# A change to a kernel

A Trainium2 kernel in raw Bass. Each change is traced through the code before it is run; then its result is given, and at the end why.

## The inputs

From the reference program:

~~~python
D_MODEL = 1024
BATCH = 1
SEQ = 512
DEPTH = 2
CHUNK = 64
N_MIXERS = 2
POOL_WINDOWS = (2, 4, 8, 16)
N_POOL_GROUPS = len(POOL_WINDOWS)
POOL_GROUP_DIM = D_MODEL // N_POOL_GROUPS
CONV_WIDTH = 3
D_FF = ((8 * D_MODEL // 3 + 255) // 256) * 256
N_SUB = 3
N_MOD = 3
RMS_EPS = 1e-6
N_POOL_LAYERS = (DEPTH + 1) // 2
N_CONV_LAYERS = DEPTH // 2
DEPTH_2 = 1
D_MIX = D_MODEL
SB_HEADS = 8
SB_HEAD_DIM = 64
D_SB = SB_HEADS * SB_HEAD_DIM
D_RG = D_MIX - D_SB
RG_BLOCKS = 8
RG_BLOCK_DIM = D_RG // RG_BLOCKS
CONV_WIDTH_2 = 4
RG_C = 8.0
D_IN_PROJ = 3 * D_SB + 2 * D_RG
Q_BLOCK = 128
PEER_HEADS = 8
PEER_N_KEYS = 128
PEER_N_EXPERTS = PEER_N_KEYS * PEER_N_KEYS
PEER_D_KEY = 256
PEER_HALF = PEER_D_KEY // 2
PEER_TOPK = 16
TOKEN_CHUNK = 128
EPS = 1e-6
_drawn_inputs = setup_inputs
def setup_inputs(seed=0):
    out = dict(first_inputs(seed))
    for name, value in second_inputs(seed + 1).items():
        if name != "x":
            out[name + "_2"] = value
    return out
def setup_inputs(seed=0):
    import zlib
    import numpy as np
    out = dict(_drawn_inputs(seed))
    spreads = {}
    factors = {'q_norm_2': 5.19,
     'k_norm_2': 5.398,
     'rg_b_a_2': 32.041,
     'rg_b_x_2': 8.0,
     'out_norm_sb_2': 9.241,
     'out_norm_rg_2': 9.088,
     'norm_ffn_2': 9.897}
    for name, (base, spread) in spreads.items():
        noise = np.random.default_rng([zlib.crc32(name.encode()), seed]).standard_normal(out[name].shape)
        drawn = base * np.exp(spread * noise) if base else spread * noise
        out[name] = __import__('jax').numpy.asarray(drawn.astype(out[name].dtype))
    for name, factor in factors.items():
        out[name] = (out[name] * factor).astype(out[name].dtype)
    return out
~~~

## The kernel

This version passes the check below. Parts that the changes do not touch are left out, as marked.

~~~python
import concourse.bass as bass
from concourse import mybir
import numpy as np
F32 = mybir.dt.float32
F32R = mybir.dt.float32r
BF16 = mybir.dt.bfloat16
U32 = mybir.dt.uint32
ALU = mybir.AluOpType
ACT = mybir.ActivationFunctionType
AXX = mybir.AxisListType.X
P = 128
T = 512
# ... lines 13 to 18 left out
LOOK = 3
SEG = {}
_at = 0
for _name, _n in (("ffn0_in", 2 * FT), ("ffn0_out", FT), ("pool", 2),
                  ("ffn1_in", 2 * FT), ("ffn1_out", FT),
                  ("ffn2_in", 2 * FT), ("ffn2_out", FT),
                  ("conv_in", 24), ("conv_out", 8),
                  ("ffn3_in", 2 * FT), ("ffn3_out", FT),
                  ("qk", 8), ("xr", 4), ("gr", 4), ("gates", 1), ("v", 4), ("mix_out", 8),
                  ("query", 16), ("up", 128), ("down", 128)):
    SEG[_name] = (_at, _n)
    _at += _n
NORM_TILES = (8, 8, 8, 8, 8, 8, 8, 8, 0, 0, 8)
ALL_NORMS = (0, 1, 2, 3, 4, 5, 6, 7, 10)
SQ_NORMS = (0, 1, 2, 3, 4, 5, 6, 10)
SPLIT_NORMS = (0, 2, 3, 4, 5, 7, 10)
XS_NORMS = (1, 2, 3, 4, 5, 7, 8, 10)
DEFERRED = (2, 3, 4, 5, 7, 8, 10)
OUT_ORDER = (4, 5, 6, 7, 0, 1, 2, 3)
OUT_AT = {1: 4, 3: 5, 5: 6, 7: 7, 12: 0, 17: 1}
LAG = 4
Z_BANK = (2, 3, 0, 1, 6)
V_BANK = (0, 1, 6, 7)
ZN = len(Z_BANK)
MEAN_COPY_AT = 10
RG_BANK = (2, 3, 6, 5)
SB_BANK = (0, 1, 4, 7)
DECAY_STEPS = 21
CORNER = {4: 0, 8: 4, 16: 12}
BAND = P + 16
N_GROUPS = _at
SMALL = {}
_at = 0
for _name, _n in (("ada_b", 18 * KT), ("norm_g", 6 * KT), ("pool_scale", KT),
                  ("conv_w", 3 * KT), ("final_g", KT), ("zero", KT), ("eps", 1), ("eps_sq", 1)):
    SMALL[_name] = _at
    _at += _n
N_SMALL = _at
SMALL2 = {}
_at = 0
for _name, _n in (("norm_mix", KT), ("q_gain", 1), ("k_gain", 1), ("conv_w2", 16), ("conv_b2", 4),
                  ("b_a", 4), ("b_x", 4), ("lam", 4), ("out_gain", KT), ("norm_ffn", KT),
                  ("zero2", KT), ("eps2", 1)):
    SMALL2[_name] = _at
    _at += _n
N_SMALL2 = _at
HEADS = 8
QK_BANK = (4, 5, 2, 3, 4, 5, 0, 1)
XR_BANK = (2, 3, 4, 5)
QUERY_BANK = (4, 5, 0, 1)
GR_BANK = (0, 1, 6, 7)
CT = 4
N_PLAIN = 5
BLK, MASK, MEAN_H, IDENT, IOTA = range(N_PLAIN)
TRI, ONES, IDENT_R, FAR = range(4)
AB_COLS = 768
AB_OFF = {1: (0, 384), 3: (384, 512), 2: (512, 768)}
PH = 8
HP = 2 * PH
NK = 128
TOP = 16
# ... lines 80 to 85 stand in the diff
TD = DT * P
LEADS = (16, 8, 8, 8)
GAPS = (16, 16, 8)
LEAD_AT = [sum(LEADS[:tt]) for tt in range(TT + 1)]
CHUNK_AT = [LEAD_AT[TT] + CHUNKS * j + sum(GAPS[:j]) for j in range(DT)]
assert CHUNK_AT[-1] + CHUNKS + GAPS[-1] == NK and all(n % 4 == 0 for n in LEADS + GAPS + (CHUNKS,))
PICKS = PH * TOP
PAIRS = ((0, 1, 16), (1, 4, 8), (4, 16, 4))
PAIR_AT = (0, 16, 40, 88)
NPAIR = PAIR_AT[-1]
RING = 4
LOWEST = -3.0e38
PIECE = 16
PIECES = NK // PIECE
UNITS = []
for _h in range(0, HEADS, 2):
    UNITS += [("outer", ((_h, 1, 0), (_h, 3, 384))), ("outer", ((_h + 1, 1, 0), (_h + 1, 3, 384))),
              ("middle", ((_h, 2, 0), (_h + 1, 2, 256))),
              ("whole", ((_h, 0, 0),)), ("whole", ((_h + 1, 0, 0),))]
PAIR = 5
LAST_OF_HEAD = {_h: PAIR * (_h // 2) + 3 + _h % 2 for _h in range(HEADS)}
TAKE_AT = {LAST_OF_HEAD[_h] + LAG + 2: _h for _h in range(HEADS)}
def lows_for(u):
    return PAIR * (u // PAIR) + max(u % PAIR, 2) + 1
def at(c, i, m):
    return c if i is None else i * m + c
def tiles_before(norms, n):
    return sum(NORM_TILES[m] for m in norms if m < n)
def scaled_before(n):
    return KT * XS_NORMS.index(n)
def build(nc, stream, ada, c_rows, smalls, consts, bands_in, smalls2, consts2, keys, u_rows, xin, out):
    KB = 1024
    def place(name, kib, shape, dt):
        return nc.alloc_sbuf_tensor_at(name, shape, dt, offset=base + int(kib * KB))
    base = (nc.sbuf_base + 63) // 64 * 64
    raw = place("raw", 0, [P, R, GB, P], F32)
    whi = place("whi", 16, [P, R, GB, P], F32R)
    wlo = place("wlo", 32, [P, R, GB, P], F32R)
    x = place("x", 48, [P, KT, T], F32)
    hhi = place("hhi", 64, [P, KT, T], F32R)
    hlo = place("hlo", 80, [P, KT, T], F32R)
    small = place("small", 96, [P, N_SMALL], F32)
    mod = place("mod", 97.25, [P, 18 * KT], F32)
    coef = place("coef", 97.875, [P, 2, 6 * KT], F32)
    ada_dot = place("ada_dot", 98.5, [P, KT], F32)
    one_col = place("one_col", 98.625, [P, 1], F32)
    corner_lo = place("corner_lo", 98.75, [P, 32], F32R)
    tok_std = place("tok_std", 98.9375, [P, 2 * TT], F32)
    tok_rstd = place("tok_rstd", 98.96875, [P, 2 * TT], F32)
    mean_d = place("mean_d", 99, [P, P], F32)
    uhi = place("uhi", 99.5, [P, FT, T], F32R)
    ulo = place("ulo", 143.5, [P, FT, T], F32R)
    silu = place("silu", 187.5, [P, 2, T], F32)
    u32 = place("u32", 191.5, [P, 2, T], F32)
    ada_raw = place("ada_raw", 195.5, [P, 2, D], F32)
    cond_row = place("cond_row", 203.5, [P, D], F32)
    first_raw = place("first_raw", 123.5, [P, KT, 2, D], F32)
# ... lines 143 to 197 left out
    r_gate = place("r_gate", 188.25, [P, CT, T], F32)
    i_gate = place("i_gate", 140, [P, CT, T], F32)
    a_dec = place("a_dec", 148, [P, CT, T], F32)
    tanh_a = place("tanh_a", 156, [P, CT, T], F32)
    qn = place("qn", 132, [P, 2, T], F32)
    cx = place("cx", 136, [P, 2, T], F32)
    sp = place("sp", 164, [P, 2, T], F32)
    ab_hi = [place(f"ab_hi{a}", at_kb, [P, 2, AB_COLS], F32R) for a, at_kb in enumerate((80, 88))]
    ab_lo = [place(f"ab_lo{a}", at_kb, [P, 2, AB_COLS], F32R) for a, at_kb in enumerate((168, 174))]
    whole_hi = place("whole_hi", 180, [P, 2, T], F32R)
    whole_lo = place("whole_lo", 184, [P, 2, T], F32R)
    w32 = place("w32", 188, [P, 2, T], F32)
    w_hi = place("w_hi", 192, [P, 2, T], F32R)
    w_lo = place("w_lo", 196, [P, 2, T], F32R)
    round_raw = place("round_raw", 195.5, [P, 4 * P], F32)
    small2 = place("small2", 202.5, [P, N_SMALL2], F32)
    decay = place("decay", 203, [P, 8, CT], F32)
    sq_plain = place("sq_plain", 203.25, [P, N_PLAIN, P], F32)
    sq_round = place("sq_round", 205.75, [P, 4, P], F32R)
    key32 = place("key32", 140, [P, HP, NK], F32)
    qt32 = place("qt32", 148, [P, 2, T], F32)
    top_v = place("top_v", 156, [P, PH, 2, TT, TOP], F32)
    top_i = place("top_i", 160, [P, PH, 2, TT, TOP], U32)
    top_b = place("top_b", 112, [P, PH, 2, TT, TOP], BF16)
    rest1 = place("rest1", 178, [P, TT, NK], F32)
    cand = place("cand", 122, [P, PH, NPAIR], F32)
    rest2 = place("rest2", 130, [P, PH, NPAIR], F32)
    is_pos = place("is_pos", 138, [P, PH, TOP, TOP], BF16)
    prod = place("prod", 142, [P, PH, TOP, TOP], BF16)
    best_v = place("best_v", 190, [P, PH, TOP], F32)
    best_p = place("best_p", 190.5, [P, PH, TOP], U32)
    pos_u = place("pos_u", 191, [P, 2, PH, TOP], U32)
    pos_f = place("pos_f", 125, [P, 2, PH, TOP], F32)
    row_step = place("row_step", 160, [P, PH, TT, TOP], BF16)
    row_at = place("row_at", 161, [P, TOP], BF16)
    pos_b = place("pos_b", 192, [P, 2, PH, TOP], BF16)
    below = place("below", 192.5, [P, PH, TOP], F32)
    expo = place("expo", 193, [P, PH, TOP], F32)
    esum = place("esum", 193.5, [P, 2, PH], F32)
    chosen = place("chosen", 194, [P, 3, PH * TOP], F32)
    iota_b = place("iota_b", 202, [P, P], BF16)
    hot_n = place("hot_n", 177, [P, 2, TC, P], F32)
    hot_m = place("hot_m", 185, [P, 2, TC, P], BF16)
    hot_w = place("hot_w", 189, [P, 2, TC, P], F32)
    pick = place("pick", 197, [P, 2, TD], BF16)
    pick_w = place("pick_w", 198.5, [P, TD], F32)
    row_v = place("row_v", 195.5, [P, PICKS], F32)
    gain0 = place("gain0", 200, [P, PICKS], F32)
    act_w = place("act_w", 200.5, [P, PICKS], F32)
    cell_u = place("cell_u", 201, [P, PICKS], U32)
    cell_v = place("cell_v", 201.5, [P, PICKS], U32)
    h_row = place("h_row", 172, [P, D], F32)
    dots = place("dots", 176, [P, PICKS], F32)
    gel = place("gel", 176.5, [P, PICKS], F32)
    ring = place("ring", 48, [P, RING, D], F32)
    spread = place("spread", 100, [P, NK, P], F32)
    g_ring = place("g_ring", 177, [P, 4, TD - P], F32)
# ... lines 255 to 261 stand in the diff
    expert_acts = nc.dram_tensor("expert_acts", (NK, P, TD), F32).ap()
    x_kept = nc.dram_tensor("x_kept", (P, KT, T), F32).ap()
    v_rows = stream.rearrange("c p g n -> (c p) (g n)")
    psum = [nc.alloc_psum_tensor(f"bank{b}", [P, T], F32) for b in range(8)]
    sems = {}
    def sem(name):
        if name not in sems:
            sems[name] = nc.alloc_semaphore(name)
        return sems[name]
    const_landed = sem("const_landed")
    raw_landed = [sem(f"raw_landed{s}") for s in range(R)]
    hi_ready = sem("hi_ready")
    lo_ready = sem("lo_ready")
    pe_groups = sem("pe_groups")
    x_ready = sem("x_ready")
    sq_ready = sem("sq_ready")
    sq_used = sem("sq_used")
    ms_ready = sem("ms_ready")
    std_ready = sem("std_ready")
    rstd_ready = sem("rstd_ready")
    xs_hi_ready = sem("xs_hi_ready")
    xs_ready = sem("xs_ready")
    shift_hi_ready = sem("shift_hi_ready")
    shifts_ready = sem("shifts_ready")
    shift_turned = sem("shift_turned")
    pair_scaled = sem("pair_scaled")
    pool_banks = sem("pool_banks")
    out_sq_ready = sem("out_sq_ready")
    out_sq_used = sem("out_sq_used")
    out_std_ready = sem("out_std_ready")
    mix_step = sem("mix_step")
    xn_ready = sem("xn_ready")
    hhi_ready = sem("hhi_ready")
    h_ready = sem("h_ready")
    silu_ready = sem("silu_ready")
    u_mul = sem("u_mul")
    uhi_ready = sem("uhi_ready")
    u_ready = sem("u_ready")
    cond_ready = sem("cond_ready")
    setup_done = sem("setup_done")
    cond_landed = sem("cond_landed")
    ada_landed = [sem(f"ada_landed{s}") for s in range(2)]
    first_landed = [sem(f"first_landed{k}") for k in range(KT)]
    ada_used = sem("ada_used")
    mod_ready = sem("mod_ready")
    coef_ready = sem("coef_ready")
    gate_ready = sem("gate_ready")
    bank_done = sem("bank_done")
    bands_hi = sem("bands_hi")
    wide_copied = sem("wide_copied")
    pool_z = sem("pool_z")
    pool_hi = sem("pool_hi")
    pool_ready = sem("pool_ready")
    pool_mixed = sem("pool_mixed")
    cgate_ready = sem("cgate_ready")
    cu_ready = sem("cu_ready")
    cv_step = sem("cv_step")
# ... lines 319 to 376 left out
    acts_stored = [sem(f"acts_stored{s}") for s in range(4)]
# ... lines 378 to 384 left out
    x_landed = sem("x_landed")
# ... lines 386 to 390 left out
    ring_used = sem("ring_used")
    gel_ready = sem("gel_ready")
# ... lines 393 to 416 left out
    assert FT == BODY * BODIES + 2 and ADA_AT[0] + BODIES == LATE and ADA_AT[1] + BODIES == ADA_AT[2] and ADA_AT[2] + BODIES == 18
    SUB_NORM = {0: 0, 1: 2, 2: 3, 3: 5}
    n_groups = N_GROUPS
    with nc.Block() as block:
        @block.sync
        def _(sp):
# ... lines 423 to 435 left out
            with sp.Fori(0, n) as i:
# ... lines 437 to 440 left out
            sp.wait_ge(ring_used, 2 * PICKS)
# ... lines 442 to 448 left out
        def _(pool):
# ... lines 450 to 454 left out
            def lo_range(first, last):
                n = (last - first) // R
                with pool.Fori(0, n) as i:
# ... lines 458 to 471 left out
            def gather(q):
                rows, cell = (u_rows, cell_u) if q < PICKS else (v_rows, cell_v)
                if q >= RING:
                    pool.wait_ge(ring_used, q - RING + 1)
                c = q % PICKS
# ... lines 477 to 480 left out
            for q in range(2 * PICKS):
                gather(q)
        @block.scalar
        def _(act):
# ... lines 485 to 529 left out
            def ffn(q):
# ... lines 531 to 553 left out
                with act.Fori(0, BODIES - 1) as i:
# ... lines 555 to 568 left out
                for half in range(2):
# ... lines 570 to 580 left out
                    with act.Fori(0, 2) as i:
# ... lines 582 to 698 left out
            for c in range(CT):
# ... lines 700 to 703 left out
                act.activation(gelu_out[:, c, :], psum[GR_BANK[c]][:, :], ACT.Gelu_apprx_tanh).then_inc(gelu_ready, 1)
# ... lines 705 to 783 left out
            act.dma_start(x_kept, x[:, :, :]).then_inc(x_stored, 16)
# ... lines 785 to 800 left out
            def store_acts(m, i):
                act.wait_ge(gelu_done, at(m + 1, i, 4))
                dst = expert_acts[m] if i is None else expert_acts[bass.ds(i * 4 + m, 1)].rearrange("a n t -> (a n) t")
                act.dma_start(dst, act_out[:, m % 4, :]).then_inc(acts_stored[m % 4], 16)
            def column(m, i, first=True):
# ... lines 806 to 808 left out
                if m >= 4:
                    act.wait_ge(acts_stored[m % 4], at(16 * (m // 4), i, 16))
                act.activation(act_out[:, m % 4, :], psum[4 + m % 4][:, 0:TD], ACT.Gelu_apprx_tanh).then_inc(gelu_done, 1)
                if m:
                    store_acts(m - 1, i)
            def columns_run(m0, n):
# ... lines 815 to 818 left out
                with act.Fori(0, n // 4) as i:
# ... lines 820 to 831 left out
                for half in range(2):
                    k = TC * (c % CHUNKS) + 4 * half
                    act.activation(spread[:, :, k:k + 4],
                                   psum[2 * (c % 2) + half][:, :].rearrange("p (m t) -> p m t", t=4), ACT.Copy).then_inc(spread_ready, 1)
            for tt in range(TT):
                columns_run(LEAD_AT[tt], LEADS[tt] - 4)
                act.wait_ge(below_ready, tt + 1)
                act.activation(expo[:, :, :], below[:, :, :], ACT.Exp).then_inc(exp_ready, 1)
                columns_run(LEAD_AT[tt + 1] - 4, 4)
            weigh(0)
            for j in range(DT):
                for k in range(CHUNKS):
                    c = CHUNKS * j + k
                    hi(up + CHUNK_AT[j] + k + LOOK)
                    if k == 1 and j:
                        act.wait_ge(spilled, 16 * PIECES * j)
                    if k:
                        take_rows(c - 1)
                    if k + 1 < CHUNKS:
                        weigh(c + 1)
                    column(CHUNK_AT[j] + k, None, False)
                take_rows(CHUNKS * j + CHUNKS - 1)
                act.wait_ge(spread_ready, 2 * CHUNKS * (j + 1))
                for k in range(GAPS[j] - 4 * (j == DT - 1)):
                    for p in (2 * k, 2 * k + 1):
                        if j < DT - 1 and p < PIECES:
                            rows = slice(PIECE * p, PIECE * p + PIECE)
                            act.dma_start(expert_weights[j][:, rows, :], spread[:, rows, :]).then_inc(spilled, 16)
                    if j < DT - 1 and k == GAPS[j] - 1:
                        weigh(CHUNKS * (j + 1))
                    column(CHUNK_AT[j] + CHUNKS + k, None)
            down = SEG["down"][0]
            def load_column(m, i):
                s = m % 4
                if m >= 4:
                    act.wait_ge(we_mul, at(m - 3, i, 4))
                if i is None:
                    g, a = expert_weights[:, :, m, :].rearrange("a n t -> n a t"), expert_acts[m]
                else:
                    g = expert_weights[:, :, bass.ds(i * 4 + m, 1), :].rearrange("a n m t -> n a (m t)")
                    a = expert_acts[bass.ds(i * 4 + m, 1)].rearrange("a n t -> (a n) t")
                act.dma_start(g_ring[:, s, :].rearrange("p (a t) -> p a t", a=DT - 1), g).then_inc(g_landed[s], 16)
                act.dma_start(act_in[:, s, :], a).then_inc(a_landed[s], 16)
            def out_step(m, i=None):
                if m >= AHEAD:
                    hi(down + m, i, 4)
                if m + 3 < NK:
                    load_column(m + 3, i)
                act.wait_ge(we_mul, at(m + 1, i, 4))
                if m >= WSLOTS:
                    act.wait_ge(pe_groups, at(down + m - WSLOTS + 1, i, 4))
                act.activation(we[m % WSLOTS][:, 0, :], we32[:, m % 2, :], ACT.Copy).then_inc(we_hi_ready, 1)
            for k in range(4):
                act.wait_ge(acts_stored[k], 16 * 3)
            for m in range(3):
                load_column(m, None)
            for k in range(4):
# ... lines 889 to 907 stand in the diff
            for tt in range(1, TT):
                act.wait_ge(y_sums, tt)
                act.activation(y[:, tt, T:D], psum[2 * tt + 1][:, :], ACT.Copy).then_inc(y_right, 1)
        @block.vector
        def _(dve):
            def ada_units(c, n, i=None, m=0):
                for u in range(c, c + n):
                    if u % KT == 0 and u >= 3 * KT:
                        dve.wait_ge(mod_ready, at(u // KT, i, m // KT))
                    dve.wait_ge(ada_landed[u % 2], at(16 * (u // 2 + 1 - KT), i, 8 * m))
                    dve.tensor_tensor_reduce(ada_raw[:, u % 2, :], ada_raw[:, u % 2, :], cond_row[:, :], 1.0, 0.0, ALU.mult, ALU.add,
                                             ada_dot[:, u % KT:u % KT + 1]).then_inc(ada_used, 1)
            def ada_finish(it, i=None, m=0):
                dve.wait_ge(ada_used, at(KT * (it + 1), i, KT * m))
                cols = mod[:, it * KT:(it + 1) * KT] if i is None else mod[:, bass.ds(i * KT + it * KT, KT)]
                bias = S("ada_b", it * KT, KT) if i is None else small[:, bass.ds(i * KT + (SMALL["ada_b"] + it * KT), KT)]
                dve.tensor_tensor(cols, ada_dot[:, :], bias, ALU.add).then_inc(mod_ready, 1)
            def scales(n):
                dve.wait_ge(mod_ready, 3 * n + 2)
                dve.scalar_tensor_tensor(coef[:, 0, n * KT:(n + 1) * KT], mod[:, (3 * n + 1) * KT:(3 * n + 2) * KT], 1.0,
                                         S("norm_g", n * KT, KT), ALU.add, ALU.mult).then_inc(coef_ready, 1)
                dve.wait_ge(coef_ready, n + 1)
            def gates(n, factor):
                dve.wait_ge(mod_ready, 3 * n + 3)
                dst, gate = coef[:, 1, n * KT:(n + 1) * KT], mod[:, (3 * n + 2) * KT:(3 * n + 3) * KT]
                if isinstance(factor, float):
                    dve.tensor_scalar(dst, gate, factor, None, ALU.mult).then_inc(gate_ready, 1)
                else:
                    dve.tensor_tensor(dst, gate, factor, ALU.mult).then_inc(gate_ready, 1)
                dve.wait_ge(gate_ready, n + 1)
            def add_square(n, k):
                s0 = tiles_before(SQ_NORMS, n)
                dve.wait_ge(sq_ready, s0 + k + 1)
                if k:
                    dve.wait_ge(sq_used, s0 + k)
                    dve.tensor_tensor(sqsum[:, :], sqsum[:, :], sq[:, k % 2, :], ALU.add).then_inc(sq_used, 1)
                else:
                    dve.tensor_copy(sqsum[:, :], sq[:, 0, :]).then_inc(sq_used, 1)
            def add_weighted(k):
                s0 = tiles_before(SQ_NORMS, 6)
                dve.wait_ge(sq_ready, s0 + k + 1)
                if k:
                    dve.wait_ge(sq_used, s0 + k)
                    dve.scalar_tensor_tensor(sqsum_g[:, :], sq[:, k % 2, :], gain_sq[:, k:k + 1], sqsum_g[:, :], ALU.mult, ALU.add)
                else:
                    dve.tensor_scalar(sqsum_g[:, :], sq[:, 0, :], gain_sq[:, 0:1], None, ALU.mult)
            def inverse_root(n):
                dve.wait_ge(std_ready, ALL_NORMS.index(n) + 1)
                dve.reciprocal(rstd[:, :], std[:, :]).then_inc(rstd_ready, 1)
                dve.wait_ge(rstd_ready, ALL_NORMS.index(n) + 1)
            def split_shift(n):
                shift = mod[:, 3 * n * KT:(3 * n + 1) * KT]
                dve.tensor_copy(shifts[:, :, 0], shift).then_inc(shift_hi_ready, 1)
                dve.wait_ge(shift_hi_ready, DEFERRED.index(n) + 1)
                dve.tensor_tensor(shifts[:, :, 1], shift, shifts[:, :, 0].bitcast(F32), ALU.subtract).then_inc(shifts_ready, 1)
            def scaled_low(n, k):
                dve.wait_ge(xs_hi_ready, scaled_before(n) + k + 1)
# ... lines 965 to 994 left out
            def decays():
# ... lines 996 to 1013 left out
                assert dstep[0] == DECAY_STEPS
            def ffn(q):
# ... lines 1016 to 1049 left out
                with dve.Fori(0, BODIES - 1) as i:
# ... lines 1051 to 1272 left out
            for u, (kind, parts) in enumerate(UNITS):
# ... lines 1274 to 1314 left out
            for r, half in enumerate((1, 0)):
# ... lines 1316 to 1347 left out
            def best_keys(t):
# ... lines 1349 to 1364 left out
                assert tops[0] == 5 * TT * (t + 1)
# ... lines 1366 to 1381 left out
            for z, (a0, a1, n) in enumerate(PAIRS):
# ... lines 1383 to 1388 left out
            cursor = [up + LOOK + LEAD_AT[TT], 0]
            def low(n=1):
                for c in range(cursor[0], cursor[0] + n):
                    lo(c)
                cursor[0] += n
            def dot(n=1):
                for q in range(cursor[1], cursor[1] + n):
                    dve.wait_ge(ring_landed[q % RING], 16 * (q // RING + 1))
                    dve.tensor_tensor_reduce(ring[:, q % RING, :], ring[:, q % RING, :], h_row[:, :], 1.0, 0.0, ALU.mult, ALU.add,
                                             dots[:, q:q + 1]).then_inc(ring_used, 1)
                cursor[1] += n
# ... lines 1400 to 1409 left out
            def best_pairs(tt):
                grid = [P, PH, TOP, TOP]
                seld()
                for z, (a0, a1, n) in enumerate(PAIRS):
# ... lines 1414 to 1464 left out
                    return
                sel(ins)
                sel(dve.scalar_tensor_tensor(cell_u[:, :], chosen[:, 0, :], float(NK), chosen[:, 1, :], ALU.mult, ALU.add))
                sel(dve.tensor_scalar(row_v[:, :], chosen[:, 1, :], float(P), float(P * SEG["down"][0]), ALU.mult, ALU.add))
                seld()
                dve.tensor_tensor(cell_v[:, :], row_v[:, :], chosen[:, 0, :], ALU.add).then_inc(cells_ready, 1)
            for tt in range(TT):
                best_pairs(tt)
            take_turned(TT - 2)
            dve.wait_ge(lo_ready, up + LOOK + LEAD_AT[TT])
            dve.wait_ge(h_row_ready, 2)
            def rows(c):
                s = c % 2
                if c >= 2:
                    dve.wait_ge(hot_used, c - 1)
                def numbers(n):
                    return iota_b[:, :].unsqueeze(1).to_broadcast([P, n, P])
                dve.tensor_tensor(hot_m[:, s, :, :], numbers(TC), hot_column(pick[:, 1, :], c, TC), ALU.is_equal).then_inc(hot_mark, 1)
                dve.tensor_tensor(hot_n[:, s, :, :], numbers(TC), hot_column(pick[:, 0, :], c, TC), ALU.is_equal).then_inc(hot_ready, 1)
            rows(0)
            for j in range(DT):
                for k in range(CHUNKS):
                    if k + 1 < CHUNKS:
                        rows(CHUNKS * j + k + 1)
                    low()
                    dot(2 - (k % 4 == 3))
                for k in range(GAPS[j] - 4 * (j == DT - 1)):
                    if j < DT - 1 and k == GAPS[j] - 2:
                        rows(CHUNKS * (j + 1))
                    low()
                    if j == DT - 1:
                        dot(2 - (k % 4 == 3))
                    elif k >= GAPS[j] - 8:
                        dot(2 - (k % 8 == 3) - (k % 8 == 7))
            down = SEG["down"][0]
            def out_step(m):
                dve.wait_ge(g_landed[m % 4], 16 * (m // 4 + 1))
                dve.wait_ge(a_landed[m % 4], 16 * (m // 4 + 1))
                if m >= 2:
                    dve.wait_ge(we_ready, m - 1)
                dve.tensor_tensor(we32[:, m % 2, 0:TD - P], act_in[:, m % 4, 0:TD - P], g_ring[:, m % 4, :], ALU.mult)
                dve.tensor_tensor(we32[:, m % 2, TD - P:TD], act_in[:, m % 4, TD - P:TD], spread[:, m, :], ALU.mult).then_inc(we_mul, 1)
                if m >= AHEAD:
                    low()
                dve.wait_ge(we_hi_ready, m + 1)
                dve.tensor_tensor(we[m % WSLOTS][:, 1, :], we32[:, m % 2, :], we[m % WSLOTS][:, 0, :].bitcast(F32),
                                  ALU.subtract).then_inc(we_ready, 1)
            def add_row(n=1):
                for q in range(cursor[1], cursor[1] + n):
                    c = q - PICKS
                    dve.wait_ge(ring_landed[q % RING], 16 * (q // RING + 1))
                    dve.wait_ge(ring_used, q)
                    dve.scalar_tensor_tensor(y[:, 0, :], ring[:, q % RING, :], act_w[:, c:c + 1], y[:, 0, :],
                                             ALU.mult, ALU.add).then_inc(ring_used, 1)
                cursor[1] += n
            dve.wait_ge(spread_ready, 2 * DT * CHUNKS)
            for k in range(4):
# ... lines 1522 to 1539 stand in the diff
                dve.tensor_copy(y[:, tt, 0:T], psum[2 * tt][:, :]).then_inc(y_left, 1)
        @block.tensor
        def _(pe):
            def three(bank, s, b, rhi, rlo, start, stop, last=None):
                pe.matmul(bank, whi[:, s, b, :], rhi, start=start, stop=False)
                pe.matmul(bank, whi[:, s, b, :], rlo, start=False, stop=False)
                return pe.matmul(bank, wlo[:, s, b, :], rhi, start=False, stop=stop)
            def row_group(bank, c, i=None, m=0, hi=None, lo=None, first=None, ready=h_ready):
                hi = hhi if hi is None else hi
                lo = hlo if lo is None else lo
                pe.wait_ge(lo_ready, at(c + 1, i, m))
                for k in range(GB):
                    if first is not None:
                        pe.wait_ge(ready, first + k + 1)
                    mm = three(bank, c % R, k, hi[:, k, :], lo[:, k, :], k == 0, k == GB - 1)
                mm.then_inc(pe_groups, 1)
            def first_pair(banks, c, first):
                pe.wait_ge(lo_ready, c + 2)
                for k in range(GB):
                    pe.wait_ge(hhi_ready, first + k + 1)
                    for g in range(2):
                        s = (c + g) % R
                        pe.matmul(banks[g][:, :], whi[:, s, k, :], hhi[:, k, :], start=k == 0, stop=False)
                        pe.matmul(banks[g][:, :], wlo[:, s, k, :], hhi[:, k, :], start=False, stop=False)
                for k in range(GB):
                    pe.wait_ge(h_ready, first + k + 1)
                    for g in range(2):
                        mm = pe.matmul(banks[g][:, :], whi[:, (c + g) % R, k, :], hlo[:, k, :], start=False, stop=k == GB - 1)
                        if k == GB - 1:
                            mm.then_inc(pe_groups, 1)
            def keep_busy(count):
                for _ in range(count):
                    pe.matmul(psum[6][:, 0:N_SMALL], mean_d[:, :], small[:, :], start=True, stop=True)
            def deferred_pair(n, banks, c):
                def shift_column(g, k, first=False, last=False):
                    s = (c + g) % R
                    out = psum[6][:, 2 * g:2 * g + 2]
                    pe.matmul(out, whi[:, s, k, :], shifts[:, k, :], start=first, stop=False, skip_group_check=True)
                    return pe.matmul(out, wlo[:, s, k, :], shifts[:, k, :], start=False, stop=last, skip_group_check=True)
                shifted = n < 6
                pe.wait_ge(lo_ready, c + 2)
                pe.wait_ge(x_ready, KT * (min(n, 8) - 1 - (n == 7)) + (7 if n in (5, 10) else 4))
                if shifted:
                    pe.wait_ge(shifts_ready, DEFERRED.index(n) + 1)
                for k in range(GB):
                    pe.wait_ge(xs_hi_ready, scaled_before(n) + k + 1)
                    for g in range(2):
                        s = (c + g) % R
                        pe.matmul(banks[g][:, :], whi[:, s, k, :], xs_hi[n][:, k, :], start=k == 0, stop=False)
                        pe.matmul(banks[g][:, :], wlo[:, s, k, :], xs_hi[n][:, k, :], start=False, stop=False)
                    if shifted:
                        shift_column(0, k, first=k == 0)
                    if k == 4:
                        mean_square(6 if n == 7 else n)
                        if n == 7:
                            pe.matmul(psum[6][:, :], mean_d[:, :], sqsum_g[:, :], start=True, stop=True).then_inc(ms_ready, 1)
                for k in range(GB):
                    pe.wait_ge(xs_ready, scaled_before(n) + k + 1)
# ... lines 1598 to 1606 left out
            def ffn(q, h_first):
# ... lines 1608 to 1621 left out
                with pe.Fori(0, BODIES - 1) as i:
# ... lines 1623 to 1643 left out
                for half in range(2):
# ... lines 1645 to 1647 left out
                    with pe.Fori(0, 2) as i:
# ... lines 1649 to 1777 left out
            def scores(u):
# ... lines 1779 to 1783 left out
                for p, (h, i, off) in enumerate(UNITS[u][1]):
# ... lines 1785 to 1817 left out
            def weighted(u):
# ... lines 1819 to 1822 left out
                for p, (h, i, off) in enumerate(parts):
# ... lines 1824 to 1924 left out
            def column(m, i):
# ... lines 1926 to 1929 left out
                row_group(psum[4 + m % 4][:, 0:TD], up + m, i, 4, hi=hhi[:, :, P:T], lo=hlo[:, :, P:T])
            def columns_run(m0, n):
                if m0 == 0:
                    for m in range(4):
                        column(m, None)
                        if m < 3:
                            keyed_scores(HP - 3 + m)
                    m0, n = 4, n - 4
                with pe.Fori(0, n // 4) as i:
                    for m in range(m0, m0 + 4):
                        column(m, i)
            def sums(c):
                s = c % 2
                pe.wait_ge(hot_ready, c + 1)
                pe.wait_ge(weights_ready, c + 1)
                if c >= 2:
                    pe.wait_ge(spread_ready, 2 * (c - 1))
                for k in range(TC):
                    out = psum[2 * s + k // 4][:, :].rearrange("p (m t) -> p t m", t=4)[:, k % 4, :]
                    mm = pe.matmul(out, hot_n[:, s, k, :], hot_w[:, s, k, :], start=True, stop=True)
                mm.then_inc(hot_used, 1)
            for tt in range(TT):
                columns_run(LEAD_AT[tt], LEADS[tt])
                if tt == 0:
                    continue
                pe.wait_ge(chosen_ready, tt)
                if tt >= 2:
                    pe.wait_ge(pick_step, 2 * (tt - 1))
                for part in range(3):
                    mm = pe.matmul(psum[0][:, part * P:(part + 1) * P], chosen[:, part, :], sq_plain[:, IDENT, :], start=True, stop=True)
                mm.then_inc(turned, 1)
            for j in range(DT):
                for k in range(CHUNKS):
                    column(CHUNK_AT[j] + k, None)
                    sums(CHUNKS * j + k)
                columns_run(CHUNK_AT[j] + CHUNKS, GAPS[j])
            down = SEG["down"][0]
            def turn_x(tt):
                for k in range(KT):
                    mm = pe.matmul(psum[2 * tt + k // 4][:, (k % 4) * P:(k % 4 + 1) * P], x_back[:, k, tt * P:(tt + 1) * P],
                                   sq_plain[:, IDENT, :], start=tt == 0 and k % 4 == 0, stop=tt == 0 and k % 4 == 3, skip_group_check=True)
                if tt == 0:
                    mm.then_inc(x_turned, 1)
            def out_rows(m, i=None):
                c = down + m
                pe.wait_ge(lo_ready, at(c + 1, i, 4))
                pe.wait_ge(we_ready, at(m + 1, i, 4))
                last = m == NK - 1
                for tt in range(1, TT):
                    if m == 0 and tt == 2:
                        pe.wait_ge(gelu_done, NK)
                    toks = slice((tt - 1) * P, tt * P)
                    for half in range(2):
                        rh, rl = (w[:, c % R, 4 * half:4 * half + 4, :].rearrange("p b n -> p (b n)") for w in (whi, wlo))
                        bank = psum[2 * tt + half][:, :]
                        pe.matmul(bank, we[m % WSLOTS][:, 0, toks], rh, start=m == 0, stop=False, skip_group_check=True)
                        pe.matmul(bank, we[m % WSLOTS][:, 1, toks], rh, start=False, stop=False, skip_group_check=True)
                        mm = pe.matmul(bank, we[m % WSLOTS][:, 0, toks], rl, start=False, stop=last, skip_group_check=True)
                    if last:
                        mm.then_inc(y_sums, 1)
# ... lines 1990 to 2002 stand in the diff
def columns(v):
    return np.ascontiguousarray(np.asarray(v).reshape(-1, P).T)
def rows_as_groups(w):
    w = np.asarray(w)
    n = w.shape[1] // P
    return w.reshape(KT, P, n, P).transpose(2, 1, 0, 3)
def layout(x, c, ada_w, ada_b, norm_g, ffn_w_in, ffn_w_out, pool_w, pool_scale, conv_w_in, conv_w, conv_w_out, final_g,
           norm_mix_2, w_in_2, q_norm_2, k_norm_2, conv_w_2, conv_b_2, rg_w_a_2, rg_b_a_2, rg_w_x_2, rg_b_x_2, rg_lambda_2,
           out_norm_sb_2, out_norm_rg_2, w_out_2, norm_ffn_2, peer_w_query_2, peer_sub_keys_2, peer_u_2, peer_v_2):
    A = np.asarray
    parts = []
    def ffn(l, s):
        g = rows_as_groups(A(ffn_w_in)[l, s])
        parts.append(np.stack([g[:FT], g[FT:]], 1).reshape(2 * FT, P, GB, P))
        w = A(ffn_w_out)[l, s].reshape(FT // 2, 2, P, 2, 4, P)
        parts.append(w.transpose(3, 0, 2, 1, 4, 5).reshape(FT, P, GB, P))
    ffn(0, 0)
    pw = A(pool_w)[0].reshape(2, 2, 2, P, 2, P)
    parts.append(pw.transpose(0, 3, 1, 2, 4, 5).reshape(2, P, GB, P))
    ffn(0, 1)
    ffn(1, 0)
    g = rows_as_groups(A(conv_w_in)[0])
    parts.append(np.stack([g[8:16], g[16:24], g[0:8]], 1).reshape(24, P, GB, P))
    parts.append(rows_as_groups(A(conv_w_out)[0]))
    ffn(1, 1)
    g = rows_as_groups(A(w_in_2)[0])
    parts.append(g[0:8])
    parts.append(g[12:16])
    parts.append(g[16:20])
    gates = np.zeros((1, P, GB, P), np.float32)
    for b in range(8):
        for part, w in enumerate((rg_w_a_2, rg_w_x_2)):
            r = slice(64 * (b % 2), 64 * (b % 2) + 64)
            gates[0, r, 2 * (b // 2) + part, r] = A(w)[0, b]
    parts.append(gates)
    v = A(w_in_2)[0][:, 1024:1536].reshape(4, 2, P, 4, P)
    parts.append(v.transpose(0, 2, 1, 3, 4).reshape(4, P, GB, P))
    parts.append(rows_as_groups(A(w_out_2)[0]))
    parts.append(rows_as_groups(A(peer_w_query_2)[0].reshape(D, HP * P)))
    u = A(peer_u_2)[0].reshape(NK, NK, KT, P).transpose(1, 3, 2, 0)
    v = A(peer_v_2)[0].reshape(NK, NK, KT, P).transpose(1, 0, 2, 3)
    parts.append(u)
    parts.append(v)
    sub_keys = np.ascontiguousarray(A(peer_sub_keys_2)[0].reshape(HP, NK, P).transpose(2, 0, 1))
    stream = np.concatenate(parts)
    ada = np.ascontiguousarray(A(ada_w).transpose(0, 2, 1)).reshape(18 * KT, P, D)
    c_rows = np.tile(A(c).reshape(1, D), (P, 1))
    smalls = np.concatenate([columns(A(ada_b)), columns(A(norm_g)), columns(A(pool_scale)), columns(A(conv_w)),
                             columns(A(final_g)), np.zeros((P, KT), np.float32), np.full((P, 1), 1e-6, np.float32), np.full((P, 1), 1e-12, np.float32)], 1)
    consts = np.full((P, P), 1 / D, np.float32)
    row, col = np.arange(P)[:, None], np.arange(BAND)[None, :]
    bands_in = np.zeros((P, 4, 2, BAND))
    for g, w in enumerate((2, 4, 8, 16)):
        inside = (row <= col) & (col < row + w)
        bands_in[:, g, 0] = inside / np.minimum(col + 1, w) - (row == col)
        bands_in[:, g, 1] = inside / w - (row == col)
    bands_in = bands_in.reshape(P, 4, 2 * BAND).astype(np.float32)
# ... lines 2060 to 2084 left out
~~~

## The check

Each version is built for the chip and then run in the instruction-level simulator with its race detector on. The run must end, and the outputs must be finite and agree with the reference within bounds. A version can fail by a data race, a semaphore race, a deadlock, NaN or inf, wrong values, a read of memory that it has not written, or a refusal by the build. The simulator fills memory that was never written with NaN and refuses most reads of bytes that still belong to an earlier tile.

## Change 1, to the kernel above

~~~diff
--- before.py
+++ after.py
@@ -80,6 +80,7 @@
 TT = T // P
 TC = 8
 AHEAD = 3
+ROWS_AT = 12
 WSLOTS = 4
 CHUNKS = P // TC
 DT = TT - 1
@@ -255,7 +256,7 @@
     act_out = place("act_out", 164, [P, 4, TD], F32)
     act_in = place("act_in", 181, [P, 4, TD], F32)
     we32 = place("we32", 187, [P, 2, TD], F32)
-    we = [place(f"we{s}", at_kb, [P, 2, TD], F32R) for s, at_kb in enumerate((190, 193, 196, 172))]
+    we = [place(f"we{s}", at_kb, [P, 2, TD], F32R) for s, at_kb in enumerate((190, 193, 196, 164))]
     x_back = place("x_back", 64, [P, KT, T], F32)
     y = place("y", 80, [P, TT, D], F32)
     expert_weights = nc.dram_tensor("expert_weights", (DT - 1, P, NK, P), F32).ap()
@@ -889,19 +890,22 @@
                 column(NK - 4 + k, None)
                 if k:
                     out_step(k - 1)
-            act.dma_start(x_back[:, :, :], x_kept).then_inc(x_landed, 16)
             store_acts(NK - 1, None)
-            act.wait_ge(ring_used, PICKS)
-            act.activation(gel[:, :], dots[:, :], ACT.Gelu_apprx_tanh).then_inc(gel_ready, 1)
-            for m in range(3, 8):
+            for k in range(2):
+                act.wait_ge(acts_stored[k], 16 * NK // 4)
+            for m in range(3, ROWS_AT):
+                if m == 8:
+                    act.dma_start(x_back[:, :, :], x_kept).then_inc(x_landed, 16)
+                    act.wait_ge(ring_used, PICKS)
+                    act.activation(gel[:, :], dots[:, :], ACT.Gelu_apprx_tanh).then_inc(gel_ready, 1)
                 out_step(m)
-            for k in range(4):
+            for k in range(2, 4):
                 act.wait_ge(acts_stored[k], 16 * NK // 4)
             act.wait_ge(x_turned, 1)
             for half in range(2):
                 act.activation(y[:, 0, half * T:(half + 1) * T], psum[half][:, :], ACT.Copy).then_inc(y0_ready, 1)
-            with act.Fori(0, (NK - 12) // 4) as i:
-                for m in range(8, 12):
+            with act.Fori(0, (NK - ROWS_AT - 4) // 4) as i:
+                for m in range(ROWS_AT, ROWS_AT + 4):
                     out_step(m, i)
             for m in range(NK - 4, NK):
                 out_step(m)
@@ -1522,18 +1526,20 @@
                 low()
                 if k:
                     out_step(k - 1)
-                dot(2 + (k == 3))
-            assert cursor == [down + AHEAD, PICKS]
-            out_step(3)
+                dot()
+            for m in range(3, 8):
+                out_step(m)
+                dot()
+            assert cursor == [down + 8, PICKS]
+            for m in range(8, ROWS_AT):
+                out_step(m)
             dve.wait_ge(gel_ready, 1)
             dve.tensor_tensor(act_w[:, :], gel[:, :], gain0[:, :], ALU.mult).then_inc(act_w_ready, 1)
-            for m in range(4, 8):
-                out_step(m)
             dve.wait_ge(y0_ready, 2)
             dve.wait_ge(act_w_ready, 1)
-            for m in range(8, NK):
+            for m in range(ROWS_AT, NK):
                 out_step(m)
-                add_row(1 + (m % 15 == 8))
+                add_row(1 + (m % 10 == 2))
             assert cursor == [n_groups, 2 * PICKS]
             for tt in range(1, TT):
                 dve.wait_ge(y_sums, tt)
@@ -1990,13 +1996,14 @@
                 if not last:
                     mm.then_inc(pe_groups, 1)
             pe.wait_ge(spread_ready, 2 * DT * CHUNKS)
-            for m in range(4):
+            for m in range(ROWS_AT):
                 out_rows(m)
-            pe.wait_ge(x_landed, 16)
-            for tt in range(TT):
-                turn_x(tt)
-            with pe.Fori(0, (NK - 8) // 4) as i:
-                for m in range(4, 8):
+                if m == ROWS_AT - 2:
+                    pe.wait_ge(x_landed, 16)
+                    for tt in range(TT):
+                        turn_x(tt)
+            with pe.Fori(0, (NK - ROWS_AT - 4) // 4) as i:
+                for m in range(ROWS_AT, ROWS_AT + 4):
                     out_rows(m, i)
             for m in range(NK - 4, NK):
                 out_rows(m)
~~~

### Trace

1. The hunks in order.
 - Constants: adds `ROWS_AT = 12`.
 - Placement: `we3` moves from 172 to 164 KiB.
 - Scalar: `x_back` DMA, `ring_used` wait and `gel` move to m == 8. The `acts_stored` waits are split: slots 0 and 1 before m=3, slots 2 and 3 after m=11. The loop bases become 12.
 - Vector: the nine last dots are spread over k=0..3 and m=3..7. `act_w` comes after `out_step(11)`, and `add_row` runs from m=12 with `m % 10 == 2`.
 - Tensor: `out_rows(0..11)` is static, with the `x_landed` wait and `turn_x` after m=10. The loop base becomes 12.

2. Space of `we3`. TD = 3·128 = 384, so one slot is 2·384·4 = 3072 B, and `we3` covers 164 to 167 KiB. `act_out` at 164 has slots of 1.5 KiB: slot 0 at 164–165.5, slot 1 at 165.5–167, slot 2 from 167. `spread` is 128·128·4 = 64 KiB from 100, so it ends exactly at 164. Only `act_out` slots 0 and 1 are shared among the late buffers printed; placements on lines 143 to 197 are left out.

3. Can `we3` be written while a store still reads `act_out` slot 0 or 1? The first writer is Scalar's `out_step(3)`. Before it stand `store_acts(NK - 1, None)` and `acts_stored[k] >= 16 * NK // 4` = 512 for k = 0, 1. Each slot has 32 stores of 16, so 512 is met only when columns 124 and 125 are stored. The Gelu writes of those slots precede their stores through `gelu_done`. Vector writes the `[:, 1, :]` half only after `we_hi_ready` reaches 4, hence later still. Ordered.

4. `h_row` occupies 172 to 176, which the old `we3` overlapped. The dots now run until after `out_step(7)`, while `out_step(3)` has already written `we3`. With `we3` at 164 none of those reads meets it. `dots` at 176–176.5, `gel` at 176.5–177 and `g_ring` from 177 are untouched by `h_row`. The move of the slot is what makes the later dots sound.

5. Does delaying the slot 2 and 3 waits let a load read an unstored column? `out_step(m)` calls `load_column(m + 3, i)`, so m=3..11 loads columns 6..14. The early wait, `acts_stored[k] >= 16 * 3`, covers columns 0..11. Column 12 is slot 0 and column 13 is slot 1, both fully waited. Column 14 is slot 2 and needs 64, which 48 does not give. However Scalar's `column(126, None)` executed `act.wait_ge(acts_stored[m % 4], at(16 * (m // 4), i, 16))`, which is 16·31 = 496 on slot 2. By then stores 2, 6, ..., 122 had landed, 14 among them. That wait is on the same issuing sequencer, ahead of the load. Column 126 is loaded at m=123, after the full wait of slots 2 and 3. Closed by the wait in `column`.

6. Vector counts. Dots: the old loop took 2+2+2+3 = 9; the new takes 4 plus 5 for m=3..7, again 9. `low` after the k loop gives down+3, then five more in m=3..7 give down+8, matching the assert. m=8..127 adds 120 for down+128 = `n_groups`. `add_row`: m=12..127 is 116 trips, plus m=12, 22, ..., 122, which is 12, giving 128 = PICKS. Both asserts hold.

7. Loop spans. Scalar and Tensor each run (128−16)/4 = 28 trips over m=12..15, so the first trip covers 12..15, trip 14 covers 68..71 and the last covers 120..123. The tail is 124..127. Slots `m % 4` and `m % 2` are unchanged by a stride of 4. In the last trip m=123 loads column 126; the tail's m=124 loads 127.

8. Could the three engines wait in a ring? Scalar at m=8 waits `ring_used >= PICKS`. Vector supplies it after `out_step(7)`, which needs `we_hi_ready` 8 from Scalar's `out_step(7)`, already issued. Vector's `out_step(8)` needs column 8, loaded at Scalar's m=5, and then `we_hi_ready` 9, which follows `gel`. Vector waits `gel_ready` only after `out_step(11)`. The dots need gathers, which wait `ring_used >= q - RING + 1`, satisfied by earlier dots.

9. Tensor waits `x_landed` after `out_rows(10)`. Scalar issued that DMA before `out_step(8)`. Scalar's `out_step(11)` needs `pe_groups >= down + 8`, met by `out_rows(7)`. Then Scalar waits `x_turned`, which needs only `out_rows(10)`, that is `we_ready` 11, given by Vector without `y0_ready`. Scalar's `out_step(12)` wants `down + 9`. No ring appears; `hi` itself and the Sync loop are left out.

10. Accumulation with the later `turn_x`. Banks 2 to 7 get `start=m == 0` from `out_rows(0)`; `turn_x` for tt ≥ 1 uses start False, so it adds into open sums at m=10 as validly as at m=3. The Trainium skill's PSUM page says such a matmul adds where the bit is set, and `out_rows(0)` wrote all columns. Banks 0 and 1 are started by tt == 0 at k=0 and k=4; the other column ranges find cleared bits and overwrite. `stop` for banks 2 to 7 stays at m=127.

11. `x_back` covers 64–80, the bytes of `hhi`. Is the last column read finished? The DMA now follows `out_step(7)`, which waited `pe_groups >= down + 4`, counted after column 127's group. Matmuls complete in program order, as the skill's TensorE page states, so the reads are over. `y[:, 0, :]` at 80–84 lies over `hlo`, and is written after `x_turned`, later than the same reads. Safe.

12. `act_w` is produced after `gel_ready`, and the first `add_row` at m=12 follows `act_w_ready` and `y0_ready` 2. The banks 0 and 1 reads by Scalar follow `x_turned`, and Tensor writes only banks 2 to 7 afterwards. `we32` reuse still rests on `we_ready >= m - 1`.

13. Weighing. No fault was found. The riskiest new accesses are `we3` over `act_out` slots 0 and 1, closed by the two 512 waits ahead of m=3, and the load of column 14, closed by the wait in `column(126)`. The remaining doubt lies in hidden placements and `hi`. The forecast is that the version passes.

Verdict before the run: it passes the check (chance of passing: 87 in 100).

### Result

The version passed the check. It also gave the right result on a Trainium2 chip.

## Why change 1 passed

A near version read memory that it had not written, or went out of bounds:

~~~text
RuntimeError: Attempt to read data for sbuf tensor h_row_183 (id: 140) accessed memory that's potentially conflicting with
  - we3_195 (line 120, 
~~~

From that version to this one:

~~~diff
--- before.py
+++ after.py
@@ -257,5 +257,5 @@
     act_in = place("act_in", 181, [P, 4, TD], F32)
     we32 = place("we32", 187, [P, 2, TD], F32)
-    we = [place(f"we{s}", at_kb, [P, 2, TD], F32R) for s, at_kb in enumerate((190, 193, 196, 172))]
+    we = [place(f"we{s}", at_kb, [P, 2, TD], F32R) for s, at_kb in enumerate((190, 193, 196, 164))]
     x_back = place("x_back", 64, [P, KT, T], F32)
     y = place("y", 80, [P, TT, D], F32)
@@ -892,4 +892,6 @@
                     out_step(k - 1)
             store_acts(NK - 1, None)
+            for k in range(2):
+                act.wait_ge(acts_stored[k], 16 * NK // 4)
             for m in range(3, ROWS_AT):
                 if m == 8:
@@ -898,5 +900,5 @@
                     act.activation(gel[:, :], dots[:, :], ACT.Gelu_apprx_tanh).then_inc(gel_ready, 1)
                 out_step(m)
-            for k in range(4):
+            for k in range(2, 4):
                 act.wait_ge(acts_stored[k], 16 * NK // 4)
             act.wait_ge(x_turned, 1)
~~~

The riskiest point is the fourth weight slot. `out_step(3)` to `out_step(7)` now alternate with `dot()`, and each dot still reads `h_row`, placed at 172 with 4 KiB. Slot `m % WSLOTS` = 3 is first written by the `out_step` of m=3, with five dots still to come, and again at m=7, with one dot still to come. In the near version `we3` stood at 172 to 175 KiB, on top of `h_row`. Its message names that pair: a read of `h_row` meeting `we3`. The rule that a read may not touch bytes taken over by another tensor comes from the check and the message.

Here `enumerate((190, 193, 196, 164))` puts `we3` at 164 to 167 KiB, clear of `h_row`. Those bytes are `act_out` slots 0 and 1, whose last stores read columns 124 and 125. The added Scalar wait, `act.wait_ge(acts_stored[k], 16 * NK // 4)` for k in range(2), requires 512, all 32 stores of each slot, before `out_step(3)`. Vector's half follows `we_hi_ready`. In the kernel before the change, `we3` at 172 was safe because all dots ended before `out_step(3)`. No run of the move without the two early waits is shown; by the code it would leave the store of column 125 unordered with Vector's write.

The trace in hindsight. The forecast was right. Steps 3 and 4 decided it: step 4 saw that the old place at 172 meets `h_row` once dots run past `out_step(3)`, which is the near version's message, and step 3 closed the new place with the two waits for 512. Step 2 left hidden placements open and steps 9 and 13 left `hi` unseen; the passing run settles these for the check, and the correct chip run shows no harm there.

To carry over. When a buffer's last readers are moved later, past the first write of a buffer sharing its bytes, check that overlap again; if the writer is moved elsewhere, look for a wait on the last reader at the new address, DMA stores included.
